# A change to a kernel

A Trainium2 kernel in Tile. Each change is traced through the code before it is run; then its result is given, and at the end why.

## The inputs

From the reference program:

~~~python
D_MODEL = 1024
BATCH = 1
SEQ = 1024
DEPTH = 1
PLE_DIM = 256
D_RG = D_MODEL // 2
RG_BLOCKS = 8
RG_BLOCK = D_RG // RG_BLOCKS
CONV_WIDTH = 4
RG_C = 8.0
D_HG = D_MODEL // 2
HG_HEAD_DIM = 128
HG_HEADS = D_HG // HG_HEAD_DIM
HG_CHUNK = 64
D_MIX = D_RG + D_HG
D_IN = 2 * D_RG + 4 * D_HG
EPS = 1e-6
DEPTH_2 = 2
CHUNK = 64
Q_BLOCK = 128
N_A = DEPTH_2 // 2
N_B = DEPTH_2 - N_A
ALPHA = (2.0 * DEPTH_2) ** 0.25
BETA = (8.0 * DEPTH_2) ** -0.25
A_HEAD_DIM = 64
A_HEADS = D_MODEL // A_HEAD_DIM
LORA_W = 64
LORA_A = 64
LORA_G = 128
GN_EPS = 64e-5
B_HEAD_DIM = 64
B_HEADS = D_MODEL // (2 * B_HEAD_DIM)
SUBLN_EPS = 1e-5
REL_BUCKETS = 32
REL_MAX_DIST = 128
D_FF = 4 * D_MODEL
LN_EPS = 1e-5
_drawn_inputs = setup_inputs
def setup_inputs(seed=0):
    out = dict(first_inputs(seed))
    for name, value in second_inputs(seed + 1).items():
        if name != "x":
            out[name + "_2"] = value
    return out
def setup_inputs(seed=0):
    import zlib
    import numpy as np
    out = dict(_drawn_inputs(seed))
    spreads = {}
    factors = {'rg_ba': 8.0,
     'rg_bx': 7.06,
     'hg_lb': 8.0,
     'ple_norm_w': 3.186,
     'b_ple_gate': 3.121,
     'a_w1_2': 8.0,
     'a_w2_2': 8.0,
     'a_a0_2': 7.095,
     'a_k_k_2': 6.255,
     'a_k_a_2': 5.414,
     'a_lnx_g_2': 5.913,
     'a_lnx_b_2': 8.0,
     'b_subln_g_2': 5.21}
    for name, (base, spread) in spreads.items():
        noise = np.random.default_rng([zlib.crc32(name.encode()), seed]).standard_normal(out[name].shape)
        drawn = base * np.exp(spread * noise) if base else spread * noise
        out[name] = __import__('jax').numpy.asarray(drawn.astype(out[name].dtype))
    for name, factor in factors.items():
        out[name] = (out[name] * factor).astype(out[name].dtype)
    return out
~~~

## The kernel

This version passes the check below. Parts that the changes do not touch are left out, as marked.

~~~python
import math
from contextlib import ExitStack
import concourse.bass as bass
from concourse import mybir
F32 = mybir.dt.float32
F32R = mybir.dt.float32r
I32 = mybir.dt.int32
AF = mybir.ActivationFunctionType
ALU = mybir.AluOpType
AX = mybir.AxisListType
PSUM = bass.MemoryType.PSUM
DRAM = bass.MemoryType.DRAM
P = 128
T = 1024
D = 1024
H2 = 512
NT = T // P
NK = D // P
# ... lines 19 to 33 left out
    def tile(self, shape, dtype, tag, **kw):
        return self.pools.get(tag, self.pools.get(None)).tile(shape, dtype, tag=tag, **kw)
# ... lines 36 to 38 left out
    def tile(self, shape, dtype, tag, **kw):
        if tag == "wr":
            return self.a.tile(shape, dtype, tag=tag, **kw)
        i = self.at.get(tag, 0)
        self.at[tag] = i + 1
        return (self.a if i % self.n < self.na else self.b).tile(shape, dtype, tag=tag, **kw)
class Net:
    def __init__(self, tc, t, ctx):
        self.tc, self.nc, self.t, self.ctx = tc, tc.nc, t, ctx
# ... lines 48 to 50 left out
    def pool(self, ctx, name, bufs, side="left", space=None):
        kw = {} if space is None else {"space": space}
        if space is not DRAM:
            kw["reuse_waits"] = "tile"
        if space is None:
            kw["side"] = side
        return ctx.enter_context(self.tc.tile_pool(name=name, bufs=bufs, **kw))
# ... lines 58 to 83 left out
        hi = wp.tile([P, nk, n], F32R, tag="wh", name="wh")
# ... lines 85 to 90 left out
                raw = wp.tile([P, kk, width], F32, tag="wr", name="wr", bufs=self.wraw)
# ... lines 92 to 115 left out
    def setup(self, early):
# ... lines 117 to 129 left out
        with ExitStack() as ctx:
            sp = self.pool(ctx, "vs", 1)
            pp = self.pool(ctx, "vp", 2, space=PSUM)
            for i, rows in enumerate((rows1, rows2)):
                r = sp.tile([P, P], F32, name=f"vr{i}")
# ... lines 135 to 227 left out
    def rg_setup(self, sm, gp):
# ... lines 229 to 267 left out
        for name in ("rg_wa", "rg_wx"):
            w = gp.tile([P, 4, P], F32, name=name)
# ... lines 270 to 280 left out
        st = []
# ... lines 282 to 337 left out
        st = {"s": [], "ke": []}
# ... lines 339 to 442 left out
    def stage2(self, yh, yl, xf, x1d):
        nc, t = self.nc, self.t
        with ExitStack() as ctx:
# ... lines 446 to 457 left out
            pt = ep.tile([P, 2, T], F32, name="pt")
# ... lines 459 to 482 left out
            for q in range(4):
# ... lines 484 to 489 left out
                for m in range(NT):
                    bank = pp.tile([P, 512], F32, tag="mm", name="psg")
                    ps, pq = bank[:, :256], bank[:, 256:]
# ... lines 493 to 530 left out
    def sigmoid(self, out, in_, bias=None):
# ... lines 532 to 536 left out
    def stage3a(self, cx, xf, abd, vd, wkv):
        nc, t = self.nc, self.t
        with ExitStack() as ctx:
# ... lines 540 to 545 left out
            mp = Tagged({"mh": mpe, "ml": mpe, None: self.pool(ctx, "lmix", 2)})
# ... lines 547 to 562 left out
                raw = wp.tile([P, D], F32, tag="wr", name="lraw", bufs=2)[:48]
# ... lines 564 to 567 left out
                    raw = wp.tile([P, D], F32, tag="wr", name="lraw", bufs=2)
# ... lines 569 to 575 left out
            def mix1(i, k, h, tag, bufs=None):
# ... lines 577 to 580 left out
                mh = mp.tile([P, H2], F32R, tag=tag + "h", name=tag + "h", bufs=bufs)
                ml = mp.tile([P, H2], F32R, tag=tag + "l", name=tag + "l", bufs=bufs)
# ... lines 583 to 585 left out
                raw = wp.tile([P, NK, n], F32, tag="wr", name="lraw", bufs=2)
# ... lines 587 to 684 left out
            def steps_r(h, xr, ks, n16, la):
                tail = []
                def step(f):
# ... lines 688 to 692 left out
                    if f < NK:
                        tail.append(self.time_mix(wk, f, h, pr, ks[f], ps, cst, abd))
# ... lines 695 to 708 left out
                return s["scores"] + s["start"] + s["subs"] + s["finish"]
            for h in range(2):
                xk, xr, xv2, ks, n16, la = [], [], [], [], [], []
                weave(steps_v(h, xv, first), steps_mix(2, h, xk), steps_wa(h, la), solves(0) if h else [])
                weave(steps_k(xk, ks, n16), steps_mix(0, h, xr), steps_g(h), [lambda: None] * 40 + solves(1) if h else [])
                if h == 0:
                    cx.close()
                    w = wkv()
                    weave(steps_r(h, xr, ks, n16, la), steps_mix(3, 1, xv2))
                else:
                    weave(steps_r(h, xr, ks, n16, la))
                xv, first = xv2, None
        return w
    def newton(self, y, a, x):
        self.ts(y.bitcast(I32), x.bitcast(I32), -0.5, ALU.mult, MAGIC, ALU.add)
        for _ in range(3):
            self.tt(a, x, y, ALU.mult)
            self.stt(a, a, -0.5, y, ALU.mult, ALU.mult)
            self.stt(y, a, 1.5, y, ALU.add, ALU.mult)
    def time_mix_pe(self, pp, f, n16, la, cst):
        nc = self.nc
        tl = la[0]
        ps = []
        for b in range(2):
            r = slice(64 * b, 64 * b + 64)
            w = cst["w2"][b]
            p = pp.tile([P, 512], F32, tag="ax", name="psl2")
            nc.tensor.matmul(out=p, lhsT=w[:, cols(f)], rhs=la[1 + b], start=True, stop=False)
            nc.tensor.matmul(out=p, lhsT=w[r, cols(f)], rhs=tl[r], start=False, stop=True)
            ps.append(p)
        pn = pp.tile([P, 512], F32, tag="ax", name="pnb")
        nc.tensor.matmul(out=pn, lhsT=cst["b48"][:, f], rhs=n16, start=True, stop=True)
        return ps[0], ps[1], pn
    def time_mix(self, wk, f, h, pr, kr, ps, cst, abd):
        nc = self.nc
        pw, pa, pn = ps
        hv = cst["hv"]
        def tmp(name):
            return wk.tile([P, 512], F32, tag="wk", name=name)
        def v3(x):
            return x.rearrange("p (c n) -> p c n", n=64)
        fc = slice(f, f + 1)
        sg = tmp("sg")
        self.sigmoid(sg, pw, hv[:, 0, fc])
        ta = tmp("ta")
        self.act(ta, pa, AF.Tanh, scale=0.5, bias=hv[:, 1, fc])
        kk = tmp("kk")
        self.stt(kk, kr, self.vec["a_k_k_2"][:, fc], pn, ALU.mult, ALU.mult)
        cs = tmp("cs")
        art = wk.tile([P, 8, 2, 64], F32, tag="ab", name="art", bufs=2)
        bkt = wk.tile([P, 8, 2, 64], F32, tag="ab", name="bkt", bufs=2)
        nc.vector.tensor_tensor_scan(out=cs, data0=self.scan, data1=sg, initial=0.0, op0=ALU.mult, op1=ALU.add)
        pt = wk.tile([P, 8, 65], F32, tag="pt", name="pt", bufs=2)
        nc.gpsimd.memset(pt[:, :, 0:1], 1.0)
        self.act(pt[:, :, 1:65], v3(cs), AF.Exp, scale=-WDEC)
        ip = sg
        self.act(ip, cs, AF.Exp, scale=WDEC)
        nc.scalar.copy(out=self.pc[:, f, 8 * h : 8 * h + 8], in_=pt[:, :, 64])
        aa, rr, bb, kt = art[:, :, 0], art[:, :, 1], bkt[:, :, 0], bkt[:, :, 1]
        self.tt(aa, v3(kk), pt[:, :, 0:64], ALU.mult)
        self.stt(kk, ta, 1.0, kk, ALU.add, ALU.mult)
        self.act(ta, ta, AF.Identity, scale=hv[:, 2, fc], bias=hv[:, 3, fc])
        self.stt(bb, v3(kk), -0.5, v3(ip), ALU.mult, ALU.mult)
        self.tt(ta, kr, ta, ALU.mult)
        self.tt(kt, v3(ta), v3(ip), ALU.mult)
        self.tt(rr, v3(pr), pt[:, :, 1:65], ALU.mult)
        pd = ip
        self.tt(v3(pd), rr, kt, ALU.mult)
        for n, x in enumerate((art, bkt)):
            nc.sync.dma_start(out=abd[n, f * P : f * P + P, 8 * h : 8 * h + 8], in_=x)
        return f, h, pd, cst
    def time_mix_bonus(self, pp, f, h, pd, cst):
        nc = self.nc
        pb = pp.tile([P, 512], F32, tag="ax", name="pb")
        for m in range(4):
            nc.tensor.matmul(out=pb[:, 2 * m : 2 * m + 2], lhsT=pd[:, cols(m)], rhs=cst["rk"][:, f], start=True, stop=True)
        nc.scalar.copy(
            out=self.bonus[:, 4 * h : 4 * h + 4, 2 * f : 2 * f + 2], in_=pb[:, 0:8].rearrange("p (m n) -> p m n", n=2)
        )
    def stage3b(self, abd, vd, yod, wkv):
        nc, t = self.nc, self.t
        NC, GQ = T // 64, wkv.GQ
        with ExitStack() as ctx:
            gp = self.pool(ctx, "grp", 2)
            mp = self.pool(ctx, "merge", 2)
            qp = self.pool(ctx, "seq", 2)
            wkv.op = self.pool(ctx, "off", 2)
            gn = self.pool(ctx, "gn", 1)
            ep = self.pool(ctx, "epi", 2)
            lp = self.pool(ctx, "lnx", 1)
            pp = self.pool(ctx, "ps4", 2, space=PSUM)
            px = self.pool(ctx, "ps4x", 3, space=PSUM)
            def bank(name):
                return px.tile([P, 512], F32, tag="x", name=name)
            loads = {0: self.wkv_load(gp, 0, abd), 1: self.wkv_load(gp, 1, abd)}
            vs = {0: self.wkv_values(qp, 0, vd)}
            wkv.fetch(mp, 0)
            for z in wkv.merge(mp, bank, 0):
                z()
            preps = {0: {}}
            for z in self.wkv_prepare(bank, gp, 0, loads.pop(0), preps[0]):
                z()
            lg = self.rowvec(lp, t["a_lnx_g_2"][0], "lnxg")
            lb = self.rowvec(lp, t["a_lnx_b_2"][0], "lnxb")
            raw = ep.tile([P, D], F32, tag="e0", name="g2raw")
            nc.sync.dma_start(out=raw, in_=t["a_g2_2"][0])
            g2h = gn.tile([P, D], F32R, name="g2h")
            g2l = gn.tile([P, D], F32R, name="g2l")
            self.split(g2h, g2l, raw)
            for b, k in enumerate((slice(0, 64), slice(64, 128))):
                nc.vector.memset(vs[0][0][b][k], 0.0)
            zs = [[gn.tile([P, 8, 64], F32, name=f"z{i}{b}") for b in range(2)] for i in range(2)]
            for z in zs:
                nc.gpsimd.memset(z[0][64:128], 0.0)
                nc.gpsimd.memset(z[1][0:64], 0.0)
            late = []
            work, NS = {}, 12
            for c in range(NC):
                i, q = c % GQ, c // GQ
                if c + 2 < NC:
                    loads[c + 2] = self.wkv_load(gp, c + 2, abd)
                prep = [None] * 4
                if c + 1 < NC:
                    vs[c + 1] = self.wkv_values(qp, c + 1, vd)
                    preps[c + 1] = {}
                    prep = self.wkv_prepare(bank, gp, c + 1, loads.pop(c + 1), preps[c + 1])
                mg = wkv.merge(mp, bank, c + 1) if c + 1 < NC else [None] * 2
                fill = [[prep[0], mg[0]], [prep[1]], [prep[2], prep[3], mg[1]]]
                if c == 1:
                    fill[2] += [lambda: wkv.fetch(mp, 1)]
                if q < 2:
                    n = 2 + q
                    if i == 0:
                        solve = wkv.solve(n, bank)
                    if i < 2:
                        fill[0] += [solve["scores"][2 * i]]
                        fill[1] += [solve["scores"][2 * i + 1]]
                        fill[2] += solve["start"] if i else []
                    else:
                        work[n] = solve
                for n, z in work.items():
                    at = c - 4 * n + 6
                    for k in range(3):
                        o = 3 * at + k
                        fill[k] += z["subs"][31 * o // NS : 31 * (o + 1) // NS]
                    if 3 * (at + 1) == NS:
                        fill[2] += z["finish"] + [lambda n=n: wkv.fetch(mp, n)]
                if late:
                    fill[2] += late.pop(0)
                if c % 2 == 0:
                    y = ep.tile([P, D], F32, tag="e1", name="ey")
                self.wkv_chunk(
                    qp, pp, c, c % 2, preps.pop(c), wkv.x[q][0][:, i], y, vs.pop(c), vs.get(c + 1), zs[c % 2], fill
                )
                if c % 2 == 1:
                    out = self.wkv_out(ep, qp, bank, c // 2, y, lg, lb, g2h, g2l, vd, yod)
                    late += [[out[0]], [out[1]]]
            for l in late:
                for z in l:
                    z()
    def wkv_load(self, gp, c, abd):
        nc = self.nc
        ars = tuple(gp.tile([P, 8, P], F32, tag=f"ar{b}", name="ar", bufs=3) for b in range(2))
        lo, hi = slice(0, 64), slice(64, 128)
        bk = gp.tile([P, 8, P], F32, tag="bk", name="bk")
        nc.gpsimd.memset(ars[0][hi], 0.0)
        nc.gpsimd.memset(ars[1][lo], 0.0)
        src = abd[:, :, c].rearrange("n (j b p) a x -> n b p j a x", b=2, p=64)
        nc.sync.dma_start(out=ars[0][lo], in_=src[0, 0].rearrange("p j a x -> p j (a x)"))
        nc.sync.dma_start(out=bk[lo], in_=src[1, 0].rearrange("p j a x -> p j (a x)"))
        for a in range(2):
            o = slice(64 - 64 * a, 128 - 64 * a)
            nc.sync.dma_start(out=ars[1][hi, :, o], in_=src[0, 1][:, :, a])
            nc.sync.dma_start(out=bk[hi, :, o], in_=src[1, 1][:, :, a])
        return ars, bk
    def wkv_values(self, qp, c, vd):
        keys = (slice(0, 64), slice(64, 128))
        sv, uv = [], []
        for b in range(2):
            x = qp.tile([P, 2, 8, 64], F32, tag=f"suv{b}", name="suv")
            self.nc.sync.dma_start(
                out=x[keys[1 - b]].rearrange("p s j v -> p s (j v)"),
                in_=vd[c * 64 : c * 64 + 64, b].unsqueeze(1).to_broadcast([64, 2, H2]),
            )
            sv.append(x[:, 0])
            uv.append(x[:, 1])
        return sv, uv
    def wkv_prepare(self, bank, gp, c, load, out):
        nc = self.nc
        ars, bk = load
        keys = (slice(0, 64), slice(64, 128))
        m = self.wkvm.unsqueeze(1).to_broadcast([P, 4, P])
        out["ars"], out["grs"] = ars, [None, None]
        def gram(b, q):
            kr, vr = keys[b], keys[1 - b]
            ac, rc = keys[b], keys[1 - b]
            if q == 0:
                out["grs"][b] = gp.tile([P, 8, 64], F32, tag=f"gr{b}", name="gr")
            gr = out["grs"][b]
            ps = bank("pm1")
            for jj in range(4):
                j = 4 * q + jj
                nc.tensor.matmul(out=ps[:, cols(jj)], lhsT=bk[:, j], rhs=ars[b][:, j], start=True, stop=True)
            p3 = ps.rearrange("p (j n) -> p j n", j=4)
            js = slice(4 * q, 4 * q + 4)
            self.tt(ars[b][vr, js, ac], p3[vr, :, ac], m[vr, :, 0:64], ALU.mult)
            self.tt(gr[:, js], p3[:, :, rc], m[:, :, 64:128], ALU.mult)
        def turn(g):
            if g == 0:
                bt = gp.tile([P, 2, 8, 64], F32, tag="bt", name="bt")
                out["bts"] = bt[:, 0], bt[:, 1]
                out["bt"] = bt
            pt = bank("pbt")
            for i in range(4):
                self.transp(pt[:, cols(i)], bk[:, 4 * g + i])
            nc.scalar.copy(
                out=out["bt"][:, :, 4 * g : 4 * g + 4].rearrange("p b j n -> p j b n"),
                in_=pt.rearrange("p (j b n) -> p j b n", j=4, b=2),
            )
        def part(b):
            gram(b, 0)
            gram(b, 1)
        return [lambda: part(0), lambda: part(1), lambda: turn(0), lambda: turn(1)]
    def wkv_chunk(self, qp, pp, c, i, prep, xt, y, vs, nvs, zs, fill):
        nc = self.nc
        ars, grs, bts = prep["ars"], prep["grs"], prep["bts"]
        keys = (slice(0, 64), slice(64, 128))
        sv, uv = vs
        def fills(k):
            for z in fill[k]:
                if z is not None:
                    z()
        def j3(x):
            return x.rearrange("p (j n) -> p j n", j=8)
        zy = []
        for b in range(2):
            z = zs[b]
            pz = pp.tile([P, 512], F32, tag=f"zy{b}", name="pz", bufs=2 - b)
            for j in range(8):
                nc.tensor.matmul(
                    out=pz[:, 64 * j : 64 * j + 64], lhsT=ars[b][:, j], rhs=sv[b][:, j], start=j == 0, stop=False,
                    skip_group_check=True,
                )
            nc.scalar.copy(out=z[keys[b]], in_=j3(pz[keys[b]]))
            zy.append(pz)
        fills(0)
# ... lines 955 to 968 left out
        if nvs is not None:
            for b in range(2):
                k = keys[b]
                t = qp.tile([P, 8, 64], F32, tag="S", name="S")[k]
# ... lines 973 to 984 left out
    def wkv_out(self, ep, qp, bank, m, y, lg, lb, g2h, g2l, vd, yod):
# ... lines 986 to 990 left out
        st = {}
        def stats():
# ... lines 993 to 1000 left out
            mu = qp.tile([P, 16], F32, tag="mu", name="mu")
# ... lines 1002 to 1011 left out
            va = qp.tile([P, 16], F32, tag="va", name="va")
            nc.vector.tensor_reduce(out=va, in_=h3(sq), axis=AX.X, op=ALU.add)
            self.ts(va, va, 1.0 / 64, ALU.mult, GN_EPS, ALU.add)
            st["rs"] = self.rsqrt(qp, va, 16)
        def apply():
# ... lines 1017 to 1020 left out
            for g in range(2):
                ps = bank("pgate")
# ... lines 1023 to 1034 left out
        self.act(junk, x, AF.Square, bias=sm, accum_out=sv)
# ... lines 1036 to 1044 left out
    def feat_pool(self, ctx):
        tp = self.pool(ctx, "mxt", 1)
        return tuple(tp.tile([P, NK, T], F32R, name=f"mx{n}") for n in "hl")
    def tail(self, fx, wa, srcd, pre, pd, w, resd, ln1, w1, w2, ln2, outd, feats):
        nc = self.nc
        xh, xl = fx
        FC = 512
        NC = 4 * D // FC
        self.wraw = 2
        with ExitStack() as ctx:
# ... lines 1055 to 1087 left out
                ps = pp.tile([P, 512], F32, tag="dn", name="psd")[:, :256]
# ... lines 1089 to 1120 left out
            def up(c, f, hs=(0, 1)):
                if hs[0] == 0:
                    u = self.unit(wp, w1, 0, NK, [c * FC + f * P], P)
                    hid[c, f] = tuple(hp.tile([P, T], F32R, tag="h" + n, name="h" + n) for n in "hl") + (u,)
# ... lines 1125 to 1137 left out
            for c in range(NC):
                if c + 1 < NC:
# ... lines 1140 to 1146 left out
            us = [self.unit(wp, w2, (NC - 1) * FC, 4, [256 * q], 256) for q in range(4)]
            for m in range(NT):
                for q in range(4):
                    down(NC - 1, m, q, us[q])
# ... lines 1151 to 1157 left out
    def attn_setup(self, ap, sp, pp, stripd):
# ... lines 1159 to 1165 left out
        lm = sp.tile([P, 256], F32, name="lm")
        nc.sync.dma_start(out=lm, in_=t["b_lam_2"][0].rearrange("a b -> (a b)").partition_broadcast(P))
        l3 = lm.rearrange("p (a b c) -> p a b c", a=2, b=2)
        pr = sp.tile([P, 2, 64], F32, name="lpr")
        self.tt(pr, l3[:, :, 0], l3[:, :, 1], ALU.mult)
        e = sp.tile([P, 2], F32, name="le")
# ... lines 1172 to 1175 left out
        oh = sp.tile([64, 384], F32, name="oh")
        rb = sp.tile([64, 8], F32, name="rb")
        for r in (slice(0, 32), slice(32, 64)):
            nc.sync.dma_start(out=oh[r], in_=t["c_bucket"])
            nc.sync.dma_start(out=rb[r], in_=t["rel_bias_2"])
        far = sp.tile([64, 8], F32, name="far")
        nc.sync.dma_start(out=far, in_=t["rel_bias_2"][15].partition_broadcast(64))
        ohr = sp.tile([64, 384], F32R, name="ohr")
        nc.scalar.copy(out=ohr, in_=oh)
        self.tt(rb, rb, far, ALU.subtract)
        rbr = sp.tile([64, 8], F32R, name="rbr")
        nc.scalar.copy(out=rbr, in_=rb)
        self.tt(rbr[32:64], rb[32:64], rbr[32:64].bitcast(F32), ALU.subtract)
        def strip(j):
            w = sp.tile([64, P], F32R, tag="rbw", name="rbw", bufs=2)
            nc.vector.tensor_copy(w, rbr[:, j : j + 1].bitcast(F32).to_broadcast([64, P]))
            ps = pp.tile([P, 512], F32, tag="x", name="pst")[:, :384]
            nc.tensor.matmul(out=ps, lhsT=w, rhs=ohr, start=True, stop=True)
            s = sp.tile([P, 384], F32, tag="strip", name="strip", bufs=2)
            nc.scalar.copy(out=s, in_=ps)
            nc.sync.dma_start(out=stripd[j].rearrange("(q r) -> q r", r=384), in_=s)
        return strip
    def attention(self, ctx, cx, fx, wa, pd, stripd, kqd, fxd, w, resd):
        nc, t = self.nc, self.t
        xh, xl = fx
        with ExitStack() as c2:
            right = lambda name, bufs, c=c2: self.pool(c, name, bufs, side="right")
            vps = [right("Va", 1, ctx), None]
            wk = right("wka", 2, ctx)
            qp, kp = right("qst", 2), right("kst", 2)
            vps[1] = right("Vb", 1)
            bp = right("bias", 2)
            pt = self.pool(c2, "psat", 2, space=PSUM)
            cm = ExitStack()
            px, pp = (self.pool(cm, f"psm{n}", n, space=PSUM) for n in (1, 3))
            ws = {}
            def project(u, h, pool, tag):
                src, d, sc = ((t["b_w_kv_2"], 0, 1.0), (t["b_w_q_2"][0], 2, 0.125))[u // 8]
                r = slice(u % 8 * P, u % 8 * P + P)
                if h == 0:
                    ws[u] = self.unit(wa, src, 0, NK, [r.start], P)
                wh, wl = ws[u] if h == 0 else ws.pop(u)
                ps = pool.tile([P, 512], F32, tag=tag, name="pskq")
                self.mm3(
                    ps, lambda k: (wh[:, k], wl[:, k]),
                    lambda k: (xh[:, k, half(h)], xl[:, k, half(h)]), range(NK),
                )
                ohl = wk.tile([P, 2, 512], F32R, tag="o", name="okq")
                oh, ol = ohl[:, 0], ohl[:, 1]
                self.act(oh, ps, AF.Copy, scale=sc)
                self.stt(ol, ps, sc, oh.bitcast(F32), ALU.mult, ALU.subtract)
                nc.sync.dma_start(out=kqd[d][r, half(h)], in_=oh.bitcast(F32))
                nc.sync.dma_start(out=kqd[d + 1][r, half(h)], in_=ol.bitcast(F32))
            vst, V = {}, {}
            def value(p, m):
                if m == 0:
                    vst["u"] = [self.unit(wa, t["b_w_kv_2"], H2 * n, 4, [D + 256 * p], 256) for n in range(2)]
                    V[p] = vps[p % 2].tile([P, NT, 256], F32, tag="V", name="V")
                us = vst["u"]
                ps = pd.tile([P, 512], F32, tag="dn", name="psv")[:, :256]
                self.mm3(
                    ps, lambda k: (xh[:, k, cols(m)], xl[:, k, cols(m)]),
                    lambda k: (us[k // 4][0][:, k % 4], us[k // 4][1][:, k % 4]), range(NK),
                )
                nc.scalar.copy(out=V[p][:, m], in_=ps)
            with ExitStack() as c3:
                for i, g in enumerate([range(3)] + [[u] for u in (3, 4, 5, 8, 9, 10, 11)] + [[12, 13]]):
                    for h in range(2):
                        for u in g:
                            project(u, h, pp, "mm")
                    if i == 0:
                        strip = self.attn_setup(bp, self.pool(c3, "as2", 1), px, stripd)
                    else:
                        strip(i - 1)
            ek = right("wke", 2)
            hs = {0: self.attn_head(0, 0, kp, qp, bp, kqd, stripd, {})}
            self.attn_head(0, 1, kp, qp, bp, kqd, stripd, hs[0])
            for m in range(NT):
                value(0, m)
            cm.close()
            def kq(u):
                return [(2, lambda h=h: project(u, h, pd, "dn")) for h in range(2)]
            def vv(p):
                return [(1, lambda m=m: value(p, m)) for m in range(NT)]
# ... lines 1260 to 1266 stand in the diff
                for w, z in l:
                    fill.setdefault(a + (b - a) * at // tot, []).append(z)
                    at += w
            for x in plan:
                spread(*x)
            last = max(fill)
            wst, X, fx2 = {}, [], []
            def turn(spilled):
                cx.close()
                fx2.append(self.feat_pool(ctx))
                for a, b, h in ((0, 4, 0), (0, 4, 1), (4, 8, 0), (4, 8, 1)):
                    n = min(b, sum(x == h for _, x in spilled))
                    for k in range(a, n, 2):
                        e = min(n, k + 2)
                        for d, x in zip(fxd, fx2[0]):
                            nc.sync.dma_start(
                                out=x[:, k:e, half(h)].bitcast(F32),
                                in_=d[k * P : e * P, half(h)].rearrange("(k p) t -> p k t", p=P),
                            )
                v = vps[0].tile([P, NT, 256], F32, tag="V", name="xa").rearrange("p (m a) b -> p m (a b)", m=2)
                X.extend([v[:, 0], v[:, 1]])
                for m in range(2):
                    v = wk.tile([P, 2, 512], F32R, tag="o", name="xb").bitcast(F32)
                    X.append(v.rearrange("p a b -> p (a b)"))
                for m in range(4):
                    nc.sync.dma_start(out=X[m], in_=resd[m * P : m * P + P, :])
            def part(q, m):
                if m == 0:
                    wst["u"] = self.unit(wa, w, 0, 4, [256 * q], 256)
                wh, wl = wst["u"]
                ps = pd.tile([P, 512], F32, tag="dn", name="psd")[:, :256]
                xh, xl = fx2[0]
                self.mm3(ps, lambda k: (xh[:, k, cols(m)], xl[:, k, cols(m)]), lambda k: (wh[:, k], wl[:, k]), range(4))
                cs = slice(256 * q, 256 * q + 256)
                self.stt(X[m][:, cs], X[m][:, cs], ALPHA, ps, ALU.mult, ALU.add)
            spread(55, 64, [(1, lambda q=q, m=m: part(q, m)) for q in range(4) for m in range(4)])
            self.attn_heads(ek, wk, kp, qp, bp, pt, pd, V, hs, fill, last, turn, fx2, kqd, stripd, fxd)
        return fx2[0], X
    def attn_head(self, j, h, kp, qp, bp, kqd, stripd, st):
        nc = self.nc
        lo, hi = slice(0, 64), slice(64, 128)
        v = [d[cols(j), :].rearrange("(s p) t -> p s t", p=64) for d in kqd]
        if h == 0:
            K = st["K"] = kp.tile([P, 2, T], F32R, tag="K", name="K")
            nc.sync.dma_start(out=K[lo].bitcast(F32), in_=v[0])
            nc.sync.dma_start(out=K[hi].bitcast(F32), in_=v[1])
            view = stripd[j][127 : 127 + 128 * 383].rearrange("(q r) -> q r", r=383)
            bias = bp.tile([P, 256], F32, tag="bias", name="bias", bufs=1)
            nc.sync.dma_start(out=bias, in_=view[:, 0:256])
            nc.vector.memset(bias[0:64, 192:256], -(2.0 ** 127))
            st["b"] = [bp.tile([P, 256], F32R, tag=n, name=n) for n in ("bh", "bl")]
            self.split(*st["b"], bias)
        qa = qp.tile([P, 2, H2], F32R, tag="qa", name="qa")
        qc = qp.tile([P, 2, H2], F32R, tag="qc", name="qc")
        for dst, src in ((qa[lo], 2), (qa[hi], 3), (qc[lo], 3), (qc[hi], 2)):
            nc.sync.dma_start(out=dst.bitcast(F32), in_=v[src][:, :, half(h)])
        st[h] = qa, qc
        return st
    def attn_heads(self, ek, wk, kp, qp, bp, pt, pd, V, hs, fill, last, turn, fx, kqd, stripd, fxd):
        nc = self.nc
        with ExitStack() as c2:
            pp = Tagged({"t": pt, "s": self.pool(c2, "psas", 2, space=PSUM)})
            Os = {}
            def scores(ps, j, qb, s, off):
                st, nk = hs[j], P * (qb + 1)
                q = slice(qb % 4 * P, qb % 4 * P + P)
                qa, qc = (x[:, s, q] for x in st[qb // 4])
                near = max(off, off + nk - 256)
                c0 = 0
                while c0 < nk:
                    n = min(nk, 512 - off if c0 == 0 else 512 + c0) - c0
                    o = ps[:, off + c0 : off + c0 + n]
                    k = st["K"][:, s, c0 : c0 + n]
                    far = near >= off + c0 + n
                    nc.tensor.matmul(out=o, lhsT=qa, rhs=k, start=True, stop=False, skip_group_check=True)
                    nc.tensor.matmul(out=o, lhsT=qc, rhs=k, start=False, stop=far, skip_group_check=True)
                    c0 += n
                o = ps[:, near : off + nk]
                r = slice(256 - (off + nk - near), 256)
                bh, bl = st["b"]
                nc.tensor.matmul(out=o, lhsT=self.identr, rhs=bh[:, r], start=False, stop=False, skip_group_check=True)
                nc.tensor.matmul(out=o, lhsT=self.identr, rhs=bl[:, r], start=False, stop=True, skip_group_check=True)
            def weights(j, qb):
# ... lines 1350 to 1359 left out
                else:
                    pss = []
                    off = P if nk == 640 else 0
                    for s in range(2):
                        ps = pp.tile([P, T], F32, tag="s", name="pss")
                        scores(ps, j, qb, s, off)
                        ps = ps[:, off : off + nk]
# ... lines 1367 to 1378 left out
                pt = ek.tile([P, NT, P], F32, tag="pt", name="pt")
# ... lines 1380 to 1386 left out
            def values(j, qb, pt, r):
                i = qb % 4
                if i == 0:
                    Os[j, qb // 4] = tuple(ek.tile([P, n], F32, tag=f"O{n}", name="O") for n in (512, 4))
                O, ss = Os[j, qb // 4]
                po = pd.tile([P, 512], F32, tag="dn", name="po")[:, :P]
# ... lines 1393 to 1422 left out
            for n in range(len(items) + 3):
                if n < len(items):
                    j, qb = items[n]
                    if j < 7 and qb == 5:
                        hs[j + 1] = self.attn_head(j + 1, 0, kp, qp, bp, kqd, stripd, {})
                    if j and qb == 1:
                        self.attn_head(j, 1, kp, qp, bp, kqd, stripd, hs[j])
# ... lines 1430 to 1440 left out
    def run(self, out):
        tc, t, nc = self.tc, self.t, self.nc
        ctx = self.ctx
# ... lines 1444 to 1449 left out
        abd = dram("abd", [2, D, T // 64, 2, 64])
# ... lines 1451 to 1456 left out
        with ExitStack() as c3:
            with ExitStack() as c2:
# ... lines 1459 to 1472 left out
                wkv = self.stage3a(
                    cx, xf, abd, vd, lambda: Wkv(self, self.pool(c2, "solve", 1, side="right"), abd, sad, sxd, snd)
                )
                self.stage3b(abd, vd, yod, wkv)
# ... lines 1477 to 1484 left out
        pd = self.pool(ctx, "psd", 2, space=PSUM)
        fx, X = self.attention(ctx, c4, fx, wa, pd, stripd, kqd, fxd, t["b_w_o_2"][0], x3d)
        self.tail(
            fx, wa, None, X, pd, t["b_w_o_2"][0], x3d, (lng[1, 0], lnb[1, 0]),
            t["mlp_w1_2"][1], t["mlp_w2_2"][1], (lng[1, 1], lnb[1, 1]), out, False,
        )
class Wkv:
    GQ = 4
    def __init__(self, net, sp, abd, sad, sxd, snd):
        self.net, self.nc, self.sp, self.abd = net, net.nc, sp, abd
        self.sad, self.sxd, self.snd = sad, sxd, snd
        self.keys = (slice(0, 64), slice(64, 128))
        self.lo = (slice(0, 32), slice(64, 96))
        self.hi = (slice(32, 64), slice(96, 128))
        self.off, self.x = {}, {}
        self.op = None
    def solve(self, q, bank):
        net, nc, sp, GQ = self.net, self.nc, self.sp, self.GQ
        keys, lo, hi = self.keys, self.lo, self.hi
        nb = 32 * GQ
        st = {}
        flat = "b k c j s t -> (b k c j) s t"
        src = self.abd.rearrange("n (j p) c a x -> n a p j c x", p=P)
        def scores(i):
            c = q * GQ + i
            if i == 0:
                if q > 1:
                    st["gb"] = self.op.tile([P, GQ, 8, 32], F32, tag="gb", name="gb", bufs=1)
                else:
                    st["gb"] = sp.tile([P, GQ, 8, 32], F32, tag="sx", name="gb")
                self.off[q] = (self.op if q == 2 else sp).tile(
                    [P, GQ, 8, 32], F32, tag="off", name="off", bufs=1 if q == 2 else 2
                )
            pool = self.op if q > 1 and i % 2 else sp
            qa, qb = (pool.tile([P, 8, 64], F32, tag=n, name=n, bufs=1) for n in ("qa", "qb"))
            nc.sync.dma_start(out=qa, in_=src[0, 0][:, :, c])
            nc.sync.dma_start(out=qb, in_=src[1, 0][:, :, c])
            ps = bank("pab")
            for b in range(2):
                for j in range(8):
                    nc.tensor.matmul(
                        out=ps[keys[b], 64 * j : 64 * j + 64], lhsT=qb[keys[b], j], rhs=qa[keys[b], j], start=True, stop=True
                    )
            p3 = ps.rearrange("p (j n) -> p j n", j=8)
            for b in range(2):
                for r, t in ((lo[b], slice(0, 32)), (hi[b], slice(32, 64))):
                    m = net.wkvm[r, t].unsqueeze(1).to_broadcast([32, 8, 32])
                    net.tt(st["gb"][r, i], p3[r, :, t], m, ALU.mult)
                nc.scalar.copy(out=self.off[q][lo[b], i], in_=p3[lo[b], :, 32:64])
            if i == GQ - 1:
                for b in range(2):
                    for k, r in ((0, lo[b]), (1, hi[b])):
                        nc.sync.dma_start(out=self.sad[q, b, k].rearrange("c j s t -> s c j t"), in_=st["gb"][r])
        def start():
            A = sp.tile([P, 32, 32], F32, tag="sa", name="sa")[:nb]
            nc.sync.dma_start(out=A, in_=self.sad[q].rearrange(flat))
            X = sp.tile([P, 32, 32], F32, tag="sx", name="sx")[:nb]
            W = sp.tile([P, 32, 32], F32, tag="sw", name="sw")[:nb]
            nc.gpsimd.memset(X, 0.0)
            nc.gpsimd.memset(X.rearrange("p s t -> p (s t)")[:, 0:1024:33], 1.0)
            st["A"], st["X"], st["W"] = A, X, W
        def sub(u):
            A, X, W = st["A"], st["X"], st["W"]
            n, k = 31 - u, u + 1
            w = W[:, 0:k, 0:n]
            a = A[:, u, u + 1 : 32].unsqueeze(1).to_broadcast([nb, k, n])
            x = X[:, 0:k, u : u + 1].to_broadcast([nb, k, n])
            net.tt(w, a, x, ALU.mult)
            net.tt(X[:, 0:k, u + 1 : 32], X[:, 0:k, u + 1 : 32], w, ALU.add)
        def finish():
            X = st["X"]
            nc.sync.dma_start(out=self.sxd[q].rearrange(flat), in_=X)
            XN = st["W"]
            nc.scalar.copy(out=XN, in_=X.rearrange("p s t -> p t s"))
            nc.sync.dma_start(out=self.snd[q].rearrange(flat), in_=XN)
        return {
            "scores": [lambda i=i: scores(i) for i in range(GQ)],
            "start": [start],
            "subs": [lambda u=u: sub(u) for u in range(31)],
            "finish": [finish],
        }
    def fetch(self, mp, q):
        nc, lo, hi, GQ = self.nc, self.lo, self.hi, self.GQ
        xt = mp.tile([P, GQ, 8, 64], F32, tag="xt", name="xt")
        xn = mp.tile([P, GQ, 8, 32], F32, tag="xn", name="xn")
        for b in range(2):
            nc.sync.dma_start(out=xn[lo[b]], in_=self.snd[q, b, 0].rearrange("c j s t -> s c j t"))
            nc.sync.dma_start(out=xt[hi[b], :, :, 32:64], in_=self.sxd[q, b, 1].rearrange("c j s t -> s c j t"))
            nc.sync.dma_start(out=xt[lo[b], :, :, 0:32], in_=self.sxd[q, b, 0].rearrange("c j s t -> s c j t"))
            nc.gpsimd.memset(xt[hi[b], :, :, 0:32], 0.0)
        self.x[q] = xt, xn
    def merge(self, mp, bank, c):
        nc, lo, hi = self.nc, self.lo, self.hi
        q, i = divmod(c, self.GQ)
        st = {}
        def first():
            xt, xn = self.x[q]
            off = self.off[q]
            p1 = bank("pt1")
            tm = st["tm"] = mp.tile([P, 8, 32], F32, tag="tm", name="tm")
            for b in range(2):
                for j in range(8):
                    nc.tensor.matmul(
                        out=p1[hi[b], 32 * j : 32 * j + 32], lhsT=off[lo[b], i, j], rhs=xn[lo[b], i, j], start=True, stop=True
                    )
                nc.scalar.copy(out=tm[hi[b]], in_=p1[hi[b], 0:256].rearrange("p (j n) -> p j n", j=8))
        def second():
            xt, xn = self.x[q]
            tm = st["tm"]
            p2 = bank("pt2")
            for b in range(2):
                for j in range(8):
                    nc.tensor.matmul(
                        out=p2[lo[b], 32 * j : 32 * j + 32], lhsT=tm[hi[b], j], rhs=xt[hi[b], i, j, 32:64],
                        start=True, stop=True,
                    )
                nc.scalar.copy(out=xt[lo[b], i, :, 32:64], in_=p2[lo[b], 0:256].rearrange("p (j n) -> p j n", j=8))
        return [first, second]
def consts():
    import numpy as np
    c = np.zeros((P, 958), np.float32)
    i = np.arange(P)
    c[:, 0:128] = np.eye(P)
    same = (i[:, None] // 64) == (i[None, :] // 64)
    c[:, 128:256] = same & (i[:, None] <= i[None, :])
    s, tq = (i % 64)[:, None], np.arange(64)[None, :]
    c[:, 256:320] = s < tq
    c[:, 320:384] = s <= tq
    for o in (398, 430):
        c[:, o] = i < 64
        c[:, o + 1] = i >= 64
    c[:, 446:958] = (np.arange(512) % 64 != 0)[None, :]
    rel = np.arange(384) - 255
    n = np.abs(rel)
    nf = np.maximum(n, 1).astype(np.float32)
    large = 8 + (np.log(nf / np.float32(8)) / np.float32(math.log(16.0)) * np.float32(8)).astype(np.int32)
    bucket = np.where(rel > 0, 16, 0) + np.where(n < 8, n, np.minimum(large, 15))
    oh = (np.arange(32)[:, None] == bucket[None, :]).astype(np.float32)
    b48 = (np.arange(48)[:, None] % 32 == (np.arange(D) // 64)[None, :]).astype(np.float32)
    return {"c_cst": c, "c_bucket": oh, "c_b48": b48}
_INS = [
    "x", "p", "norm_mix_w", "w_in", "conv_w", "conv_b", "rg_wa", "rg_ba", "rg_wx", "rg_bx", "rg_lambda", "hg_lb",
    "hg_norm_w", "w_out", "ple_norm_w", "w_ple_gate", "b_ple_gate", "w_ple_proj", "final_norm_w", "a_mu_2",
    "a_w_r_2", "a_w_k_2", "a_w_v_2", "a_w_o_2", "a_w0_2", "a_w1_2", "a_w2_2", "a_a0_2", "a_a1_2", "a_a2_2", "a_g1_2",
    "a_g2_2", "a_k_k_2", "a_k_a_2", "a_r_k_2", "a_lnx_g_2", "a_lnx_b_2", "b_w_kv_2", "b_w_q_2", "b_lam_2",
    "b_subln_g_2", "b_w_o_2", "rel_bias_2", "mlp_w1_2", "mlp_w2_2", "ln_g_2", "ln_b_2",
]
def kernel(**inputs):
    import numpy as np
    import concourse.bacc as bacc
    import concourse.tile as tile
    from concourse.bass_utils import run_bass_kernel_spmd
    nc = bacc.Bacc("TRN2", target_bir_lowering=False, num_devices=1)
    arrays, t = {}, {}
    data = {n: np.ascontiguousarray(inputs[n]) for n in _INS}
    data.update(consts())
    for name, a in data.items():
        arrays[f"in_{name}_dram"] = a
        t[name] = nc.dram_tensor(f"in_{name}_dram", a.shape, mybir.dt.from_np(a.dtype), kind="ExternalInput").ap()
    out = nc.dram_tensor("out_0_dram", (1, T, D), F32, kind="ExternalOutput").ap()
    with tile.TileContext(nc, schedule_with_timeline_sim=True) as tc, ExitStack() as ctx:
        Net(tc, t, ctx).run(out[0])
    r = run_bass_kernel_spmd(nc, [arrays], core_ids=[0])
    return r.results[0]["out_0_dram"]
~~~

## The check

Each version is built for the chip and then run in the instruction-level simulator with its race detector on. The run must end, and the outputs must be finite and agree with the reference within bounds. A version can fail by a data race, a semaphore race, a deadlock, NaN or inf, wrong values, a read of memory that it has not written, or a refusal by the build. The simulator fills memory that was never written with NaN and refuses most reads of bytes that still belong to an earlier tile. Tile gives a tile its slot at its first write; tiles of one tag take their slots in the order in which the code first writes them, while other ready work may be reordered; a deadlock over slots is found when the kernel is built.

## Change 1, to the kernel above

~~~diff
--- before.py
+++ after.py
@@ -1260,7 +1260,7 @@
             def mixed(a, b):
                 n = len(b)
                 return [x for i, y in enumerate(b) for x in a[len(a) * i // n : len(a) * (i + 1) // n] + [y]]
-            plan = [(0, 16, mixed(kq(6), vv(1))), (16, 32, mixed(kq(14) + kq(7), vv(2))), (32, 48, mixed(kq(15), vv(3)))]
+            plan = [(0, 16, mixed([], vv(1))), (16, 32, mixed(kq(6), vv(2))), (32, 42, mixed(kq(14), vv(3))), (42,53,kq(7)+kq(15))]
             fill = {}
             def spread(a, b, l):
                 tot, at = sum(w for w, _ in l), 0
~~~

### Trace

1. One hunk, one line: `plan`. Entry (0,16) loses `kq(6)` and keeps `vv(1)`. Entry (16,32) becomes `kq(6)` with `vv(2)`. Entry (32,48) becomes (32,42) with `kq(14)` and `vv(3)`. A new entry (42,53) holds `kq(7)+kq(15)`. Touched: PSUM tag `dn` of pool `psd`, tag `V` in `vps[0]` and `vps[1]`, staging tag `o`, weight units, DRAM `kqd`, and `last`.

2. Is every projection still issued, and before its head load? The early loop projects 0-5 and 8-13; the plan must supply 6, 7, 14, 15, and does so once each. With eight query blocks per head, the load `if j < 7 and qb == 5` falls at n=45 for head 6 and n=53 for head 7; the second q half loads at n=49 and n=57.

3. Positions follow `a + (b - a) * at // tot`. In (16,32), tot=12: `kq(6)` at 20 and 28. In (32,42), `kq(14)` stands at at=3 and at=9, so n=34 and n=39. In (42,53), tot=8: at=0,2,4,6 gives 42, 44, 47, 50. Head 7 therefore has K and q written by 50, before 53. Tile orders the DRAM read after the write. This closes the missing-data suspicion.

4. Does the empty list break `mixed([], vv(1))`? With len(a)=0 both slice ends are 0, so only the values stand, at 0, 2, ..., 14. V[1] is the first tile in `vps[1]` and waits for nobody.

5. Does `turn` free the inputs too early? `last = max(fill)` is taken after the plan loop and becomes 50, formerly 46. The `part` work starts at 55. The call site of `turn` is left out, but no planned projection stands after 50. The two `xb` tiles take tag `o` after the projections.

6. Slots of `V`: `vps[0]` and `vps[1]` have one buffer each. V[3] replaces V[1]. V[1] serves heads 2 and 3, items 16 to 31. The first write of V[3] is `nc.scalar.copy(out=V[p][:, m], in_=ps)` at m=0, and it must wait until the values matmuls of item 31 have read V[1].

7. What does a waiting `value` hold? It has already written `ps = pd.tile([P, 512], F32, tag="dn", name="psv")`, and that bank stays taken until the copy reads it. `psd` has 2 buffers. The item's own product uses `po = pd.tile([P, 512], F32, tag="dn", name="po")`, the same two slots.

8. Before the change, (32,48) with tot=12 and width 16 put v0 at 32, v1 at 33, v2 at 34. One slot is held by v0 from step 32; the other stays free for `po` until v1 at 33. After the change the width is 10: v0 at 32, v1 at 32+10//12=32, v2 at 33, k0 at 34, v3 at 36. So v0 and v1 now stand together in step 32.

9. Can the last `po` of V[1] come after both? Item 31 enters at n=31. The loop runs `len(items) + 3` trips, so its stages trail by up to three steps; the stage lines are left out. If `values` trailed by three, the old plan would already have both slots held by v0 and v1 before item 31's `po` at 34, and it passes; so the trail is at most two. The printed chain is weights, then `pt`, then `values`, which fits a trail of two: item 31's `po` at n=33.

10. With that trail, v0 takes one `dn` slot and v1 the other in step 32. Both copies wait for V[3]'s slot, which waits for item 31's values, which wait for a `dn` slot. Tiles of one tag are first written in code order, so `po` cannot pass them. The cycle closes at build time. With a trail of one and fills issued last, no cycle forms.

11. The same test on V[2] over V[0]: v0 at 16, v1 at 17, v2 at 18, since (16,32) now has the old (32,48) spacing. Item 15 then sits exactly as item 31 did before, so that place closes.

12. Weighing: projection order and data hold; nothing points to wrong values or unwritten reads. The fault met first is the squeezed pair v0, v1 in step 32, holding both `dn` banks while V[1] is still needed. It rests on the unseen stage distance, which the old plan bounds and the +3 suggests. The forecast is a slot deadlock found at the build.

Verdict before the run: it deadlocks (chance of passing: 27 in 100).

### Result

The version deadlocked.

~~~text
DeadlockException: Deadlock detected!
Tile xa_24954 (needed by I-24957, InstDMACopy from kernel.py::1292) is waiting for a slot of tag 'V' of pool 'Va' (bufs=1); all of that tag's slots are held by V_22568.
Tile K_24548 (needed by I-24549, InstDMACopy from kernel.py::1311) is waiting for a slot of tag 'K' (without tag= or offset=, a tile's tag is its name) of pool 'kst' (bufs=2); all of that tag's slots are held by K_23381, K_23954.
Tile wh_24410 (needed by I-24414, InstTensorCopy from kernel.py::70) is waiting for a slot of tag 'wh' (without tag= or offset=, a tile's tag is its name) of pool 'wma' (bufs=3); all of that tag's slots are held by wh_23631, wh_23637, wh_23820.
Tile wr_25212 (needed by I-25213, InstDMACopy from kernel.py::93) is waiting for a slot of tag 'wr' (without tag= or offset=, a tile's tag is its name) of pool 'wma' (bufs=2); all of that tag's slots are held by wr_24412, wr_24730.
Tile bias_25036 (needed by I-25037, InstDMACopy from kernel.py::1315) is waiting for a slot of tag 'bias' (without tag= or offset=, a tile's tag is its name) of pool 'bias' (bufs=1); all of that tag's slots are held by bias_24551.
Tile bh_24554 (needed by I-24556, InstTensorCopy from kernel.py::70) is waiting for a slot of tag 'bh' (without tag= or offset=, a tile's tag is its name) of pool 'bias' (bufs=2); all of that tag's slots are held by bh_23387, bh_23960.
Tile V_23643 (needed by I-23669, InstTensorCopy from kernel.py::1240) is waiting for a slot of tag 'V' (without tag= or offset=, a tile's tag is its name) of pool 'Vb' (bufs=1); all of that tag's slots are held by V_21601.
Tile po_23726 (needed by I-23727, InstMatmult from kernel.py::1395) is waiting for a slot of tag 'dn' of pool 'psd' (bufs=2); all of that tag's slots are held by psv_23644, psv_23670.
[cut]
~~~

## Trying a fix

Step 10 found it: `psv_23644` and `psv_23670` are v0 and v1, holding both `dn` slots of `psd`; `V_23643` waits on `V_21601`, and `po_23726` cannot start. A repair must separate v0 from v1; the message is cut, and its `xa` and `K` waits are likely downstream.

~~~diff
--- before.py
+++ after.py
@@ -1261,5 +1261,5 @@
                 n = len(b)
                 return [x for i, y in enumerate(b) for x in a[len(a) * i // n : len(a) * (i + 1) // n] + [y]]
-            plan = [(0, 16, mixed([], vv(1))), (16, 32, mixed(kq(6), vv(2))), (32, 42, mixed(kq(14), vv(3))), (42,53,kq(7)+kq(15))]
+            plan = [(0, 16, mixed([], vv(1))), (16, 32, mixed(kq(6), vv(2))), (32, 44, mixed(kq(14), vv(3))), (44, 53, kq(7) + kq(15))]
             fill = {}
             def spread(a, b, l):
~~~

With width 12 and `tot` 12, v0, v1 and v2 return to 32, 33 and 34, as in the passing plan. `kq(14)` stands at 35 and 41, before head 6 loads at 45. The last value is at 43, so the final projections, at 44, 46, 48 and 50, do not overlap its weight units, and they precede 53. `last` remains 50. The remaining risk is the later `turn`, whose call and spill bookkeeping are left out; the first deadlock may have hidden a fault there. Chance of passing: 87 in 100.

The patched version passed the check.

The run confirms that v0 at 32 and v1 at 33 break the cycle, and that no slot deadlock was hidden behind it; the patched version was not run on a chip. The patch cures the fault. The words "must separate" in the try are too strict: v0 and v1 could also share a step if that step came after item 31's product. The patch gives up two steps of the narrowed range for `V[3]`, and the first projection of head 7 moves from 42 to 44. The stage distance and the call of `turn` remain unseen. The range (16,32) already has width 16 and needs no mending.

## Why change 1 failed

A value block whose copy waits for a V slot keeps its `dn` bank, so at most one such block may stand before the last product that reads the old V. The rule follows from the two buffers of `psd` and the check's text on first writes in code order. Before the change, a width of 16 for a weight of 12 kept v1 one step behind v0 and left a bank for that product.

On a chip. The build stops while the instructions are being ordered, so no program exists and nothing reaches a chip.

The trace in hindsight. The forecast was right. Steps 8 and 10 decided it, and both hold: the narrowed width puts v0 and v1 in step 32, and the two banks they hold close the cycle. The positions in steps 3, 4, 5 and 8 recount as stated. Step 9 rested on left-out stage lines: "fits a trail of two" is a guess. A trail of one with the fills issued first would also close the cycle, so the message settles that the cycle exists, not the exact trail. It rules out the harmless case in step 10, a trail of one with fills last. Step 11's closing of V[2] over V[0] agrees with the message, in which V[2] already holds the slot of `Va`.

To carry over. When fill work for a tile that must wait for an older tile's slot is rescheduled, recompute each entry's step and check that the tiles whose release waits for that slot never hold every slot that the old tile's last readers still need.
